# A change to a kernel

A Trainium2 kernel in raw Bass. Each change is traced through the code before it is run; then its result is given, and at the end why.

## The inputs

From the reference program:

~~~python
D_MODEL = 1024
BATCH = 1
SEQ = 512
DEPTH = 2
DEC_BATCH = 8
DEC_SEQ = 16
PAST_LEN = 128
CHUNK = 64
GROUP_W = D_MODEL // 4
HEAD_DIM = 64
N_HEADS_G = GROUP_W // HEAD_DIM
POOL_WINDOWS = (2, 4, 8, 16)
POOL_GW = GROUP_W // len(POOL_WINDOWS)
POOL_STATE = max(POOL_WINDOWS) - 1
CONV_W = 3
RWKV_DECAY_RANK = 32
RWKV_A_RANK = 32
RWKV_GATE_RANK = 64
RWKV_IN = 3 * GROUP_W + RWKV_DECAY_RANK + RWKV_A_RANK + RWKV_GATE_RANK
RWKV_SPLITS = (GROUP_W, 2 * GROUP_W, 3 * GROUP_W, 3 * GROUP_W + RWKV_DECAY_RANK,
               3 * GROUP_W + RWKV_DECAY_RANK + RWKV_A_RANK)
POOL_IN = GROUP_W
CONV_IN = 3 * GROUP_W
SB_IN = 3 * GROUP_W
PROJ_IN = POOL_IN + RWKV_IN + CONV_IN + SB_IN
PROJ_SPLITS = (POOL_IN, POOL_IN + RWKV_IN, POOL_IN + RWKV_IN + CONV_IN)
D_FF = 256 * ((8 * D_MODEL // 3 + 255) // 256)
Q_BLOCK = 128
RMS_EPS = 1e-6
GN_EPS = 64e-5
kernel_name = 'hybrid_stream_encoder_step'
_drawn_inputs = setup_inputs
def setup_inputs(seed: int = 0) -> dict:
    key = jax.random.key(seed)
    kk = jax.random.split(key, 32)
    L, D, G, H, N = DEPTH, D_MODEL, GROUP_W, N_HEADS_G, HEAD_DIM
    def nrm(i, shape, s):
        return jax.random.normal(kk[i], shape, jnp.float32) * s
    return {
        'x_prompt': nrm(0, (BATCH, SEQ, D), 1.0),
        'x_sample': nrm(1, (DEC_BATCH, DEC_SEQ, D), 1.0),
        'cache_sb_k': nrm(2, (L, DEC_BATCH, PAST_LEN, H, N), 1.0),
        'cache_sb_v': nrm(3, (L, DEC_BATCH, PAST_LEN, H, N), 1.0),
        'state_wkv': nrm(4, (L, DEC_BATCH, H, N, N), 0.5),
        'state_shift': nrm(5, (L, DEC_BATCH, RWKV_IN), 1.0),
        'state_conv': nrm(6, (L, DEC_BATCH, CONV_W - 1, G), 1.0),
        'state_pool': nrm(7, (L, DEC_BATCH, POOL_STATE, G), 1.0),
        'norm_g': 1.0 + nrm(8, (L, 6, D), 0.05),
        'ffn_w_gate': nrm(9, (L, 2, D, D_FF), D ** -0.5),
        'ffn_w_up': nrm(10, (L, 2, D, D_FF), D ** -0.5),
        'ffn_w_down': nrm(11, (L, 2, D_FF, D), D_FF ** -0.5),
        'w_in': nrm(12, (L, D, PROJ_IN), D ** -0.5),
        'w_out': nrm(13, (L, D, D), D ** -0.5),
        'pool_w': nrm(14, (L, len(POOL_WINDOWS), POOL_GW, POOL_GW), POOL_GW ** -0.5),
        'pool_scale': 1.0 + nrm(15, (L, G), 0.1),
        'rwkv_mu': jax.random.uniform(kk[16], (L, RWKV_IN), jnp.float32),
        'rwkv_w0': jax.random.uniform(kk[17], (L, G), jnp.float32, -6.0, -1.0),
        'rwkv_w2': nrm(18, (L, RWKV_DECAY_RANK, G), 0.1),
        'rwkv_a0': nrm(19, (L, G), 0.1),
        'rwkv_a2': nrm(20, (L, RWKV_A_RANK, G), 0.1),
        'rwkv_g2': nrm(21, (L, RWKV_GATE_RANK, G), RWKV_GATE_RANK ** -0.5),
        'rwkv_k_k': 1.0 + nrm(22, (L, G), 0.1),
        'rwkv_k_a': 1.0 + nrm(23, (L, G), 0.1),
        'rwkv_r_k': nrm(24, (L, H, N), 0.1),
        'rwkv_ln_w': 1.0 + nrm(25, (L, G), 0.05),
        'rwkv_ln_b': nrm(26, (L, G), 0.02),
        'conv_w': nrm(27, (L, CONV_W, G), CONV_W ** -0.5),
    }
def setup_inputs(seed=0):
    import zlib
    import numpy as np
    out = dict(_drawn_inputs(seed))
    spreads = {}
    factors = {'rwkv_ln_w': 3.159, 'rwkv_ln_b': 7.579}
    for name, (base, spread) in spreads.items():
        noise = np.random.default_rng([zlib.crc32(name.encode()), seed]).standard_normal(out[name].shape)
        drawn = base * np.exp(spread * noise) if base else spread * noise
        out[name] = __import__('jax').numpy.asarray(drawn.astype(out[name].dtype))
    for name, factor in factors.items():
        out[name] = (out[name] * factor).astype(out[name].dtype)
    return out
~~~

## The kernel

This version passes the check below. Parts that the changes do not touch are left out, as marked.

~~~python
import math
from contextlib import ExitStack
import concourse.bass as bass
from concourse import mybir
from concourse.alu_op_type import AluOpType as ALU
F32 = mybir.dt.float32
F32R = mybir.dt.float32r
ACT = mybir.ActivationFunctionType
P = 128
DEPTH, D, TP, NSTR, TS, PAST = 2, 1024, 512, 8, 16, 128
T = TP + NSTR * TS
TT = T // P
PT = TP // P
GROUPS = (slice(0, 384), slice(384, T))
GROUP_TILES = ((0, 1, 2), (3, 4))
DC = D // P
# ... lines 17 to 19 left out
FF = 2816
FT = FF // P
# ... lines 22 to 26 left out
SLOTS = 8
NSLOT = 4
# ... lines 29 to 33 left out
W_SB = [19, 20, 17, 18, 15, 16]
SB_FIRST = 15
W_CONV = [9, 10, 11, 12, 13, 14]
# ... lines 37 to 39 left out
DECAY_AT, A_AT, GATE_AT, KK_AT, BONUS_AT, TAILS_AT, V_AT, POOL_AT, K_AT = 5, 6, 7, 8, 10, 16, 18, 18, 19
DOWN_CUTS = [(0, 7), (7, 14), (14, 22)]
# ... lines 42 to 48 stand in the diff
    VEC[_n] = (sum(c for _, c in VEC.values()), _c)
# ... lines 50 to 63 left out
        at, n = CON[name]
# ... lines 65 to 128 left out
def build(nc, io):
    es = ExitStack()
    with es:
        sems = {}
        def sem(name):
            name = STEP_OF[name][0] if name in STEP_OF else name
            if name not in sems:
                sems[name] = es.enter_context(nc.semaphore(name))
            return sems[name]
        def sb(name, shape, dt=F32, stack=es):
            return stack.enter_context(nc.sbuf_tensor(name, shape, dt))
        XT = sb("xT", [P, DC, T])
        WHI = [sb(f"w_hi{s}", [P, SLOTS, P], F32R) for s in range(NSLOT)]
        WLO, RAW = [], []
# ... lines 143 to 147 left out
        scope = ExitStack()
# ... lines 149 to 151 left out
        ACC = sb("square_sums", [P, T])
# ... lines 153 to 158 left out
        scope = ExitStack()
        H = sb("h_split", [P, DC, 2, T], F32R, scope)
        scope.close()
        scope = ExitStack()
        Y = sb("y", [P, DC, T], stack=scope)
        scope.close()
        scope = ExitStack()
        KCT = sb("k_cacheT", [P, GC, NSTR, PAST], stack=scope)
        scope.close()
        scope = ExitStack()
# ... lines 169 to 172 left out
        scope = ExitStack()
# ... lines 174 to 176 left out
        scope = ExitStack()
        sb("h_front_again", [P, 2 * 2 * T], stack=scope)
        scope.close()
        scope = ExitStack()
        sb("h_front_once_more", [P, 2 * 2 * T], stack=scope)
        RULE_ROWS = sb("rule_rows", [P, 2 * TT, G], stack=scope)
# ... lines 183 to 189 stand in the diff
        VROWS = [sb(f"vec_rows{l}", [NV, P], stack=scope) for l in range(DEPTH)]
        scope.close()
        scope = ExitStack()
        sb("xs_front", [P, (RC - 1) * T], stack=scope)
        SEER = sb("see_masks", [P, 3, P], F32R, scope)
        scope.close()
        scope = ExitStack()
        YM = sb("y_mixer", [P, DC, T], stack=scope)
        scope.close()
        scope = ExitStack()
# ... lines 200 to 204 left out
        SBQ = sb("sb_qkv", [P, 6, T], stack=mix)
# ... lines 206 to 209 left out
        GA = sb("gate", [P, GC, T], stack=mix)
# ... lines 211 to 213 left out
        scope = ExitStack()
# ... lines 215 to 221 left out
        CV = sb("conv_in", [P, 6, T], stack=scope)
        scope.close()
        scope = ExitStack()
# ... lines 225 to 229 left out
        scope = ExitStack()
# ... lines 231 to 250 left out
        PS = es.enter_context(nc.psum_tensor("ps", [P, 8, 512], F32))
        PSF = PS[:].rearrange("p b n -> p (b n)")
        def pset(q):
            return PSF[:, q * 1024 + 128:q * 1024 + 128 + T]
        def psetg(q, g):
            return PSF[:, q * 1024 + 128 + GROUPS[g].start:q * 1024 + 128 + GROUPS[g].stop]
        def psets(q):
# ... lines 258 to 265 stand in the diff
        RESET = BV[:, 1, :]
        SBF = SBQ[:].rearrange("p s t -> p (s t)")
        at = 3 * T
# ... lines 269 to 316 left out
        def ffn_block(l, f):
            return l * LAYER_BLOCKS + f * (FFN_BLOCKS + NW + DC)
        def in_block(l):
            return l * LAYER_BLOCKS + FFN_BLOCKS
        def out_block(l):
# ... lines 322 to 327 stand in the diff
        def late_tiles(e):
            return (5, 6) if e % 3 == 1 else (6,)
        def late_set(m):
            return 3 if m == 5 else m % 2
# ... lines 332 to 344 left out
        w_gu_v = [io[n].rearrange("l f (c p) n -> l f p c n", p=P) for n in ("ffn_w_gate", "ffn_w_up")]
        w_dn_v = io["ffn_w_down"].rearrange("l f (c p) n -> l f p c n", p=P)
        @block.sync
        def _(sp):
            def load_block(b, src, n=SLOTS, later=0):
                s, u = b % NSLOT, b // NSLOT
                if u:
                    sp.wait_ge(sem(f"block_used{s}"), u + later)
                    sp.sem_inc(sem("slot_seen"), 1)
# ... lines 354 to 363 stand in the diff
                        sp.sem_inc(sem("slot_seen"), 1)
                        sp.dma_start(RAW[s][:], w_gu_v[q % 2][l, f, :, :, bass.ds((i * 2 + q // 2) * P, P)]).then_inc(sem(f"raw_loaded{s}"), 16)
                for m in range(DC):
                    for b, (r0, r1) in enumerate(DOWN_CUTS):
                        load_block(down_block(l, f, m, b), w_dn_v[l, f, :, r0:r1, m * P:(m + 1) * P], r1 - r0)
# ... lines 369 to 378 left out
            for l in range(DEPTH):
# ... lines 380 to 382 left out
                for t, w in enumerate(W_TILES):
# ... lines 384 to 393 left out
                    if t == 5:
                        sp.wait_ge(sem("state_placed"), nth(l, "state_placed"))
                        for dst, name in ((RESET, "reset"), (ICNT[:].rearrange("p g n -> p (g n)"), "icnt"), (IW[:], "iw")):
                            at, n = CON[name]
                            sp.dma_start(dst, io["consts"][:, at:at + n]).then_inc(sem("tables_loaded"), 16)
# ... lines 399 to 441 left out
            for i in range(TT):
# ... lines 443 to 446 left out
                dst = io["y_prompt"][0, i * P:(i + 1) * P, :] if i < PT else io["y_sample"].rearrange("b t n -> (b t) n")
                sp.dma_start(dst, IO[:, i, :]).then_inc(sem("y_stored"), 16)
# ... lines 449 to 453 left out
        def _(pool):
            def low(b, n=SLOTS, later=0):
                s, u = b % NSLOT, b // NSLOT
                pool.wait_ge(sem(f"hi_ready{s}"), u + 1 + later)
                nc.gpsimd.tensor_tensor(WLO[s][:, 0:n], RAW[s][:, 0:n], WHI[s][:, 0:n].bitcast(F32), ALU.subtract).then_inc(sem(f"lo_ready{s}"), 1)
# ... lines 459 to 462 left out
            def cross(p):
                b0 = first_block(p)
                for q in range(3):
                    low(b0 + q)
                for k in range(1, DC):
                    add_squares(p, 0, k)
                    if k == 4:
# ... lines 470 to 479 stand in the diff
            for l in range(DEPTH):
# ... lines 481 to 483 left out
                for t in range(4, NW + 3):
                    low(in_block(l) + t)
# ... lines 486 to 504 left out
        def _(act):
            A = nc.scalar.activation
            def round_weights(b, n=SLOTS, later=0):
                s, u = b % NSLOT, b // NSLOT
                act.wait_ge(sem(f"raw_loaded{s}"), 16 * (u + 1 + later))
                A(WHI[s][:, 0:n], RAW[s][:, 0:n], ACT.Copy).then_inc(sem(f"hi_ready{s}"), 1)
            def round_down(l, f, q):
                if q < len(DOWN_CUTS) * DC:
                    m, b = divmod(q, len(DOWN_CUTS))
                    r0, r1 = DOWN_CUTS[b]
                    round_weights(down_block(l, f, m, b), r1 - r0)
            def after_use(b):
                act.wait_ge(sem(f"block_used{b % NSLOT}"), b // NSLOT + 1)
            def x_high(p, g, k):
# ... lines 519 to 521 left out
                A(H[:, c, 0, GROUPS[g]], XT[:, c, GROUPS[g]], ACT.Copy, scale=vec(l, "norm_g", 2 * s * DC + c)).then_inc(sem(f"h_hi{g}"), 1)
            def x_square(p, g, k):
                c = DC - 1 - k
                A(SQ[:, k - 1, GROUPS[g]] if k else ACC[:, GROUPS[g]], XT[:, c, GROUPS[g]], ACT.Square).then_inc(sem(f"squares{g}"), 1)
# ... lines 526 to 541 left out
            def last_copy(e):
                A((YM if e % 3 == 1 else Y)[:, DC - 1, GROUPS[1]], psetg(1, 1), ACT.Copy).then_inc(sem("y7_copied"), 1)
            def post_root(e, g):
                half = e % 3 != 1
                act.wait_ge(sem(f"norm_sums{g}"), 2 * e + 2)
                A(GCOLS[g], POST_SUMS[g], ACT.Sqrt, bias=EPSC[:, 1:2] if half else EPSC[:, 0:1], scale=(4.0 if half else 1.0) / D).then_inc(sem(f"norm_root{g}"), 1)
            def pre_root(p, g):
                act.wait_ge(sem(f"norm_sums{g}"), 2 * p + 1)
                A(GCOLS[g], PRE_SUMS[g], ACT.Sqrt, bias=EPSC[:, 0:1], scale=1.0 / D).then_inc(sem(f"norm_root{g}"), 1)
# ... lines 551 to 597 left out
            def y_square(e, m):
                act.wait_ge(sem("y_copied"), copies_before(e) + m + 1)
# ... lines 600 to 634 stand in the diff
                    y_square(e, m)
                for b in range(3):
                    round_down(l, f, 21 + b)
# ... lines 638 to 825 left out
        def _(dve):
# ... lines 827 to 836 left out
            def after_use(b):
                dve.wait_ge(sem(f"block_used{b % NSLOT}"), b // NSLOT + 1)
# ... lines 839 to 849 left out
            def cross(p):
# ... lines 851 to 872 left out
                    V.scalar_tensor_tensor(out=XT[:, c, GROUPS[g]], in0=TMP[g][n], scalar=vec(l0, "norm_g", (2 * s0 + 1) * DC + c),
                                           in1=XT[:, c, GROUPS[g]], op0=ALU.mult, op1=ALU.add).then_inc(sem(f"x_ready{g}"), 1)
# ... lines 875 to 887 left out
                def h_low(g, k):
                    c = DC - 1 - k
                    dve.wait_ge(sem(f"h_hi{g}"), p * DC + k + 1)
                    V.scalar_tensor_tensor(out=H[:, c, 1, GROUPS[g]], in0=XT[:, c, GROUPS[g]], scalar=vec(l1, "norm_g", 2 * s1 * DC + c),
                                           in1=H[:, c, 0, GROUPS[g]].bitcast(F32), op0=ALU.mult, op1=ALU.subtract).then_inc(sem(f"h_ready{g}"), 1)
# ... lines 893 to 914 left out
                        V.scalar_tensor_tensor(out=Yb[:, c, GROUPS[1]], in0=Yb[:, c, GROUPS[1]], scalar=vec(l0, "norm_g", (2 * s0 + 1) * DC + c),
                                               in1=POST_SPREAD[1], op0=ALU.mult, op1=ALU.mult).then_inc(sem("last_terms"), 1)
# ... lines 917 to 939 left out
                pre_rstd(1)
# ... lines 941 to 969 stand in the diff
            V.memset(EPSC[:, 2:3], GN_EPS)
# ... lines 971 to 988 left out
            for l in range(DEPTH):
# ... lines 990 to 992 left out
                def u_evac(t):
# ... lines 994 to 996 left out
                    if w in W_RWKV or w in W_POOL:
# ... lines 998 to 1000 left out
                        V.tensor_tensor(ds[:, c, :, pre:], by_stream(src[:, TP:T]), by_stream(ACC[:, TP:T]), ALU.mult).then_inc(sem("u_out"), 1)
                    else:
                        dst = SBQ[:, w - SB_FIRST, :] if w in W_SB else CV[:, w - W_CONV[0], :]
                        V.tensor_tensor(dst, src, ACC[:], ALU.mult).then_inc(sem("u_out"), 1)
# ... lines 1005 to 1308 left out
                invert(slice(0, PT * NH)).then_inc(sem("inverse_rows"), 1)
# ... lines 1310 to 1320 left out
                invert(slice(PT * NH, TT * NH)).then_inc(sem("sample_inverse_rows"), 1)
# ... lines 1322 to 1332 left out
        def _(pe):
# ... lines 1334 to 1336 left out
            def busy(bank, n):
                for _ in range(n):
                    MM(PS[:, bank, 0:2 * P], IDENT, CONS[:, 0:2 * P], start=True, stop=True, skip_group_check=True)
# ... lines 1340 to 1348 stand in the diff
                return end
            def block_ready(b, later=0):
                pe.wait_ge(sem(f"lo_ready{b % NSLOT}"), b // NSLOT + 1 + later)
            def used(end, b):
                end.then_inc(sem(f"block_used{b % NSLOT}"), 1)
            def token_sums(out, g, bufs):
                for n, src in enumerate(bufs):
                    for k, i in enumerate(GROUP_TILES[g]):
                        end = MM(out[:, k:k + 1], src[:, i * P:(i + 1) * P], ONES[:, 0:1], start=n == 0 and k == 0, stop=n == len(bufs) - 1, skip_group_check=True)
                return end
            def post_sums(e, g):
                pe.wait_ge(sem(f"y7_squares{g}"), e + 1)
                token_sums(POST_SUMS[g], g, (ACC, SGB)).then_inc(sem(f"norm_sums{g}"), 1)
            def post_spread(e, g):
                pe.wait_ge(sem(f"norm_diag{g}"), 2 * e + 2)
                MM(POST_SPREAD[g], ONES, ACC[:, GROUPS[g]], start=True, stop=True).then_inc(sem(f"norm_spread{g}"), 1)
            def pre_sums(p, g):
                pe.wait_ge(sem(f"squares_summed{g}"), (p + 1) * (DC - 1))
                token_sums(PRE_SUMS[g], g, (ACC,)).then_inc(sem(f"norm_sums{g}"), 1)
# ... lines 1368 to 1372 left out
            def cross(p):
                e, b0 = p - 1, first_block(p)
                def part(g, q, k, w, j):
# ... lines 1376 to 1378 left out
                def high_ready(q):
                    pe.wait_ge(sem(f"hi_ready{(b0 + q) % NSLOT}"), (b0 + q) // NSLOT + 1)
# ... lines 1381 to 1420 left out
                for k in range(DC):
                    h_low(1, k)
                    for q in range(3):
                        end = part(1, q, k, 0, 1)
                        if k == DC - 1:
# ... lines 1426 to 1432 stand in the diff
                        pre_spread(p, 0)
                    if c == 4:
                        pre_spread(p, 1)
                used(end, b0 + 3)
# ... lines 1437 to 1452 stand in the diff
                        pe.wait_ge(sem("y_copied"), copies_before(e) + m - 1)
# ... lines 1454 to 1462 stand in the diff
                    blk, (r0, r1) = down_block(l, f, m, b), DOWN_CUTS[b]
                    for r in range(r0, r1):
                        yield r, product(m % 2, blk % NSLOT, r - r0, hidden_row(r), g, r == 0, r == FT - 1)
                m, last = DC - 2, len(DOWN_CUTS) - 1
                pe.wait_ge(sem("y_copied"), copies_before(e) + m - 1)
                for b in range(last):
# ... lines 1469 to 1509 left out
            for l in range(DEPTH):
# ... lines 1511 to 1532 left out
                for t in range(4, NW - 1):
# ... lines 1534 to 1536 left out
                    if t == V_AT:
                        block_ready(in_block(l) + t)
                        for c in range(DC):
                            if c == DC // 2:
                                pe.wait_ge(sem("tails_out"), nth(l, "tails_out"))
                                for i in range(TT):
                                    for g in range(GC):
# ... lines 1544 to 1550 stand in the diff
                    if t == DECAY_AT:
                        pe.wait_ge(sem("mix_inputs_loaded"), (l + 1) * 7 * 16)
# ... lines 1553 to 1680 left out
                block_ready(in_block(l) + t)
                pe.wait_ge(sem("u_out"), l * NW + t - 1)
                order = (2, 3, 6, 7, 0, 1, 4, 5)
                for c in order:
                    if c == order[2]:
# ... lines 1686 to 1692 stand in the diff
                for it in range(UNITS + 1):
# ... lines 1694 to 1868 left out
                for p, k, within, steps in rule_slots():
                    intra(p, k, within)
                    for t, c, part in steps:
                        chain(t, c, part)
                b0 = out_block(l)
# ... lines 1874 to 1880 stand in the diff
                pe.wait_ge(sem("yr_out"), l * (CHUNKS + 1) + CHUNKS)
# ... lines 1882 to 1937 left out
                out_chunks(1, others[2:])
# ... lines 1939 to 1945 stand in the diff
                        for e in range(2):
# ... lines 1947 to 1953 left out
                for m in range(2, 5):
                    pe.wait_ge(sem("y_copied"), copies_before(e) + m - 1)
                    whole(m % 2, b0 + m)
                pe.wait_ge(sem("sample_state_out"), nth(l, "sample_state_out"))
                for m in (5, 6, 7):
                    if m > 5:
# ... lines 1960 to 1970 stand in the diff
                            post_sums(e, 0)
# ... lines 1972 to 2010 left out
def kernel(**inputs):
# ... lines 2012 to 2016 left out
    for name in _INS:
        a = _np.ascontiguousarray(inputs[name])
        arrays[f"in_{name}"] = a
        io[name] = nc.dram_tensor(f"in_{name}", a.shape, mybir.dt.from_np(a.dtype), kind="ExternalInput").ap()
    arrays["in_consts"] = constants(_np)
    io["consts"] = nc.dram_tensor("in_consts", (P, NCON), F32, kind="ExternalInput").ap()
    for name, shape in _OUTS:
        io[name] = nc.dram_tensor(f"out_{name}", shape, F32, kind="ExternalOutput").ap()
# ... lines 2025 to 2027 left out
~~~

## The check

Each version is built for the chip and then run in the instruction-level simulator with its race detector on. The run must end, and the outputs must be finite and agree with the reference within bounds. A version can fail by a data race, a semaphore race, a deadlock, NaN or inf, wrong values, a read of memory that it has not written, or a refusal by the build. The simulator fills memory that was never written with NaN and refuses most reads of bytes that still belong to an earlier tile.

## Change 1, to the kernel above

~~~diff
--- before.py
+++ after.py
@@ -42,7 +42,11 @@
 GU_BLOCKS = 2 * FT
 FFN_BLOCKS = GU_BLOCKS + len(DOWN_CUTS) * DC
 LAYER_BLOCKS = 2 * FFN_BLOCKS + NW + DC
-LAST_ROW = FT - 1
+WINO_FROM = 4
+WINO = FT - WINO_FROM
+NHALF = T // 2
+KHALF = DC // 2
+HI_TURNED, HI_EXTRA = 12, 4
 VEC = {}
 for _n, _c in (("norm_g", 6 * DC), ("pool_scale", GC), ("mu", RC), ("w0", GC), ("a0", GC), ("k_k", GC),
                ("k_a", GC), ("r_k", GC), ("ln_w", GC), ("ln_b", GC), ("conv_w", CONV_W * GC)):
@@ -183,7 +187,27 @@
         scope.close()
         sb("h_region", [P, 2 * DC * T])
         scope = ExitStack()
-        HID = sb("hidden_split", [P, LAST_ROW, 2, T], F32R, scope)
+        HU = sb("hidden", [P, FT, T], stack=scope)
+        TURNED_RAW = sb("token_sums_raw", [P, 3, KHALF, 2, NHALF], stack=scope)
+        XRAW = sb("weight_sums_raw", [P, 3, KHALF, P], stack=scope)
+        scope.close()
+        scope = ExitStack()
+        HLO = sb("hidden_lo", [P, FT, T], F32R, scope)
+        TS_ = sb("token_sums", [P, 3, KHALF, 2, NHALF], F32R, scope)
+        XLO = sb("weight_sums_lo", [P, 3, KHALF, P], F32R, scope)
+        XHI = sb("weight_sums_hi", [P, 3, KHALF, P], F32R, scope)
+        P1S = sb("first_product", [P, NHALF], stack=scope)
+        U2S = sb("second_sum", [P, NHALF], stack=scope)
+        U3S = sb("third_sum", [P, NHALF], stack=scope)
+        scope.close()
+        scope = ExitStack()
+        sb("hidden_kept", [P, FT, T], stack=scope)
+        HI_T = sb("hidden_hi", [P, HI_TURNED, T], F32R, scope)
+        HI_X = sb("hidden_hi_more", [P, HI_EXTRA, T], F32R, scope)
+        scope.close()
+        scope = ExitStack()
+        sb("hidden_before", [P, 16, T], stack=scope)
+        T4RAW = sb("fourth_sum_raw", [P, KHALF, NHALF], stack=scope)
         scope.close()
         scope = ExitStack()
         IO = sb("token_rows", [P, TT, D], stack=scope)
@@ -258,8 +282,35 @@
             return PSF[:, q * 1024:(q + 2) * 1024].rearrange("p (g n) -> p g n", g=2)[:, :, 128:128 + T]
         def vec(l, name, c):
             return LVS[l][:, VEC[name][0] + c:VEC[name][0] + c + 1]
+        def hidden_high(r):
+            if r < HI_TURNED:
+                return HI_T[:, r, :]
+            r -= HI_TURNED
+            if r < HI_EXTRA:
+                return HI_X[:, r, :]
+            r -= HI_EXTRA
+            return H[:, KHALF + r // 2, r % 2, :]
         def hidden_row(r):
-            return H[:, DC - 1] if r == LAST_ROW else HID[:, r]
+            return hidden_high(r), HLO[:, r, :]
+        def chunk(c):
+            return H[:, c, 0, :], H[:, c, 1, :]
+        SECOND, FIRST, THIRD = range(3)
+        X1, X2, X4 = range(3)
+        FRONT, REAR = slice(0, KHALF), slice(KHALF, DC)
+        EARLY, LATE = slice(0, NHALF), slice(NHALF, T)
+        def bank(c, k):
+            return PS[:, 4 * (c % 2) + k, 0:NHALF]
+        A_, C_, D_, B_ = range(4)
+        def two_banks(c, k):
+            at = 4 * (c % 2) + k
+            return PS[:, at:at + 2, 0:NHALF]
+        def weight_bank(c, k):
+            return PS[:, 4 * (c % 2) + k, :].rearrange("p (c n) -> p c n", n=P)
+        def by_half(ap):
+            return ap.rearrange("p (h n) -> p h n", h=2)
+        TBANKS = PS[:, 4:8, 0:NHALF]
+        def weight_slots(n, c):
+            return [(ffn_block(*divmod(n, 2)) + 2 * c + q) % NSLOT for q in (0, 1)]
         SGB, HB = SCR[:, 0, :], SCR[:, 1, :]
         STIN = BV[:].rearrange("p g t -> p (g t)")[:, 0:RWKV_IN]
         STIN2 = KK[:].rearrange("p g t -> p (g t)")
@@ -322,6 +373,10 @@
             return in_block(l) + NW
         def down_block(l, f, m, b):
             return ffn_block(l, f) + GU_BLOCKS + m * len(DOWN_CUTS) + b
+        def pair_count(n, i, c):
+            return i * 2 + (n * WINO + c - WINO_FROM)
+        def pair_blocks(n, i, c):
+            return [i + ((ffn_block(*divmod(n, 2)) + 2 * c + q) // NSLOT + 1) for q in (0, 1)]
         def tile_end(e, m):
             l, s = divmod(e, 3)
             return out_block(l) + m if s == 1 else down_block(l, s // 2, m, len(DOWN_CUTS) - 1)
@@ -354,10 +409,13 @@
                 sp.dma_start(RAW[s][:, 0:n, :], src).then_inc(sem(f"raw_loaded{s}"), 16)
             def load_pair(l, f, i, qs=range(4)):
                 for q in qs:
-                    load_block(ffn_block(l, f) + q, w_gu_v[q % 2][l, f, :, :, (q // 2) * P:(q // 2 + 1) * P])
+                    j = i * 2 + q // 2
+                    load_block(ffn_block(l, f) + 4 * i + q, w_gu_v[q % 2][l, f, :, :, j * P:(j + 1) * P])
             def load_ffn(l, f):
-                with sp.Fori(1, FT // 2) as i:
-                    for q in range(4):
+                for i in range(1, WINO_FROM // 2 + 1):
+                    load_pair(l, f, i)
+                with sp.Fori(WINO_FROM // 2 + 1, FT // 2) as i:
+                    for q in (1, 0, 3, 2):
                         b = ffn_block(l, f) + q
                         s, u = b % NSLOT, b // NSLOT
                         sp.wait_ge(sem(f"block_used{s}"), u + i)
@@ -470,10 +528,28 @@
                         low(b0 + 3)
                 for k in range(1, DC):
                     add_squares(p, 1, k)
+            def low_half(s, part):
+                return nc.gpsimd.tensor_tensor(WLO[s][:, part], RAW[s][:, part], WHI[s][:, part].bitcast(F32), ALU.subtract)
+            def sums_low(n, i, c):
+                k, (ug, uu) = pair_count(n, i, c) + 1, pair_blocks(n, i, c)
+                gate, up = weight_slots(n, c)
+                pool.wait_ge(sem(f"hi_ready{gate}"), ug)
+                pool.wait_ge(sem("second_weights"), k)
+                low_half(gate, FRONT).then_inc(sem("front_low"), 1)
+                pool.wait_ge(sem(f"hi_ready{up}"), uu)
+                nc.gpsimd.tensor_tensor(WLO[up][:], RAW[up][:], WHI[up][:].bitcast(F32), ALU.subtract).then_inc(sem(f"lo_ready{up}"), 1)
+                pool.wait_ge(sem("fourth_high"), k)
+                nc.gpsimd.tensor_tensor(XLO[:, X4], XRAW[:, X4], XHI[:, X4].bitcast(F32), ALU.subtract).then_inc(sem("fourth_low"), 1)
+                low_half(gate, REAR).then_inc(sem(f"lo_ready{gate}"), 1)
             def ffn(l, f):
-                with pool.Fori(1, FT // 2) as i:
-                    for q in range(4):
-                        low(ffn_block(l, f) + q, SLOTS, i)
+                n = l * 2 + f
+                for q in range(4, 2 * WINO_FROM):
+                    low(ffn_block(l, f) + q)
+                sums_low(n, WINO_FROM // 2, 0)
+                sums_low(n, WINO_FROM // 2, 1)
+                with pool.Fori(WINO_FROM // 2, FT // 2 - 1) as i:
+                    for c in (2, 3):
+                        sums_low(n, i, c)
                 for m in range(DC):
                     for b, (r0, r1) in enumerate(DOWN_CUTS):
                         low(down_block(l, f, m, b), r1 - r0)
@@ -600,35 +676,93 @@
                 if m >= 2:
                     act.wait_ge(sem("y_added"), adds_before(e) + m - 1)
                 A(SGB if m else ACC[:], (YM if e % 3 == 1 else Y)[:, m, :], ACT.Square).then_inc(sem("y_squares"), 1)
-            def gate_up(n, b0, i, jj, last=False):
-                j = i * 2 + jj
-                first = isinstance(i, int) and j == 0
-                round_next(b0, 4 if first else 2 * jj + 3, i)
-                act.wait_ge(sem("gate_scaled"), j + (n * FT + 1))
+            def silu(n, j):
+                act.wait_ge(sem("gate_scaled"), n * FT + j + 1)
                 A(SGB, SGB, ACT.Silu).then_inc(sem("silu"), 1)
+            def base_second(n, l, f):
+                act.wait_ge(sem("up_scaled"), n * FT + 2)
+                for c in range(KHALF):
+                    end = A(TBANKS[:, c], XT[:, c, LATE], ACT.Copy, scale=vec(l, "norm_g", 4 * f * DC + c))
+                end.then_inc(sem("token_base"), 1)
+            def token_highs(n):
+                act.wait_ge(sem("token_sums"), 3 * n + 1)
+                A(TS_[:, FIRST, :, 0, :], TURNED_RAW[:, FIRST, :, 1, :], ACT.Copy).then_inc(sem("token_highs"), 1)
+                act.wait_ge(sem("token_sums"), 3 * n + 2)
+                A(TS_[:, THIRD, :, 0, :], TBANKS, ACT.Copy).then_inc(sem("token_highs"), 1)
+                A(TS_[:, SECOND, :, 0, :], TURNED_RAW[:, SECOND, :, 1, :], ACT.Copy).then_inc(sem("token_highs"), 1)
+            def fourth_high(n, l, f):
+                act.wait_ge(sem("token_sums"), 3 * n + 3)
+                after_use(ffn_block(l, f) + 7)
+                A(H[:, FRONT, 0, LATE], T4RAW[:], ACT.Copy).then_inc(sem("token_fourth_high"), 1)
+            def pair_silu(n, i, c):
+                act.wait_ge(sem("gate_scaled"), i * 2 + (n * FT + c + 1))
+                A(two_banks(c, A_), two_banks(c, A_), ACT.Silu).then_inc(sem("silu"), 1)
+            def first_kept(n, i, c):
+                act.wait_ge(sem("p1_in"), pair_count(n, i, c) + 1)
+                A(P1S[:], bank(c, A_), ACT.Copy).then_inc(sem("p1_kept"), 1)
+            def sums_high(n, i, c, first=False):
+                k, (ug, uu) = pair_count(n, i, c) + 1, pair_blocks(n, i, c)
+                gate, up = weight_slots(n, c)
+                act.wait_ge(sem(f"raw_loaded{up}"), uu * 16)
+                act.wait_ge(sem("up_scaled"), i * 2 + (n * FT + c - 1))
+                A(weight_bank(c, B_), RAW[up][:, FRONT], ACT.Copy).then_inc(sem("a21_copied"), 1)
+                act.wait_ge(sem(f"raw_loaded{gate}"), ug * 16)
+                A(WHI[gate][:], RAW[gate][:], ACT.Copy).then_inc(sem(f"hi_ready{gate}"), 1)
+                act.wait_ge(sem("third_weights"), k)
+                A(WHI[up][:], RAW[up][:], ACT.Copy).then_inc(sem(f"hi_ready{up}"), 1)
+                act.wait_ge(sem("second_weights"), k)
                 if not first:
-                    round_next(b0, 2 * jj + 4, i)
-                act.wait_ge(sem("hidden"), j + (n * FT + 1))
-                A(H[:, DC - 1, 0, :] if last else HID[:, j, 0, :], HB, ACT.Copy).then_inc(sem("hidden_hi"), 1)
-            def round_next(b0, q, i):
-                if isinstance(i, int):
-                    b = i * 4 + q
-                    if b < GU_BLOCKS:
-                        round_weights(b0 + b)
-                    else:
-                        m, c = divmod(b - GU_BLOCKS, len(DOWN_CUTS))
-                        round_weights(b0 + b, DOWN_CUTS[c][1] - DOWN_CUTS[c][0])
-                else:
-                    round_weights(b0 + q, SLOTS, i)
+                    act.wait_ge(sem("p5_in"), k - 1)
+                A(XHI[:, X1], weight_bank(c, B_), ACT.Copy).then_inc(sem("extra_highs"), 1)
+                if not first:
+                    act.wait_ge(sem("p6_in"), k - 1)
+                A(XHI[:, X2], weight_bank(c, D_), ACT.Copy).then_inc(sem("extra_highs"), 1)
+                act.wait_ge(sem("fourth_weights"), k)
+                A(XHI[:, X4], XRAW[:, X4], ACT.Copy).then_inc(sem("fourth_high"), 1)
+            def row_high(n, r):
+                act.wait_ge(sem("hidden"), n * FT + r + 1)
+                A(hidden_high(r), HU[:, r, :], ACT.Copy).then_inc(sem("hidden_hi"), 1)
             def ffn(l, f):
-                n, b0, e = l * 2 + f, ffn_block(l, f), l * 3 + 2 * f
-                for jj in (0, 1):
-                    gate_up(n, b0, 0, jj)
-                with act.Fori(1, FT // 2 - 1) as i:
-                    for jj in (0, 1):
-                        gate_up(n, b0, i, jj)
-                gate_up(n, b0, FT // 2 - 1, 0)
-                gate_up(n, b0, FT // 2 - 1, 1, True)
+                n, b0, e, i0 = l * 2 + f, ffn_block(l, f), l * 3 + 2 * f, WINO_FROM // 2
+                round_weights(b0 + 4)
+                silu(n, 0)
+                round_weights(b0 + 5)
+                base_second(n, l, f)
+                silu(n, 1)
+                round_weights(b0 + 6)
+                token_highs(n)
+                round_weights(b0 + 7)
+                silu(n, 2)
+                sums_high(n, i0, 0, True)
+                silu(n, 3)
+                fourth_high(n, l, f)
+                first_kept(n, i0, 0)
+                sums_high(n, i0, 1)
+                with act.Fori(i0, FT // 2 - 1) as i:
+                    for c in (1, 2):
+                        pair_silu(n, i, c - 1)
+                        first_kept(n, i, c)
+                        sums_high(n, i, c + 1)
+                i, w = FT // 2 - 1, (n + 1) * WINO
+                pair_silu(n, i, 0)
+                first_kept(n, i, 1)
+                act.wait_ge(sem("p6_in"), w)
+                for r in range(4):
+                    row_high(n, r)
+                round_down(l, f, 0)
+                act.wait_ge(sem("p5_in"), w)
+                for r in range(4, 8):
+                    row_high(n, r)
+                round_down(l, f, 1)
+                act.wait_ge(sem("p7_in"), w)
+                for r in range(8, HI_TURNED):
+                    row_high(n, r)
+                pair_silu(n, i, 1)
+                act.wait_ge(sem("p3_in"), w)
+                for r in range(HI_TURNED, FT):
+                    if r == 17:
+                        round_down(l, f, 2)
+                    row_high(n, r)
                 for m in range(6):
                     for b in range(3):
                         round_down(l, f, m * 3 + 3 + b)
@@ -941,29 +1075,140 @@
                 rstd_kept(0)
                 rstd_kept(1)
                 fence()
-            def gate_up(n, b0, i, jj, last=False):
-                j = i * 2 + jj
+            def gate_up(n, b0, j):
                 for k, (dst, name) in enumerate(((SGB, "gate_scaled"), (HB, "up_scaled"))):
-                    b = b0 + 2 * jj + k
-                    dve.wait_ge(sem(f"block_used{b % NSLOT}"), i + (b // NSLOT + 1))
-                    V.tensor_tensor(dst, pset(2 * jj + k), ACC[:], ALU.mult).then_inc(sem(name), 1)
+                    after_use(b0 + 2 * j + k)
+                    V.tensor_tensor(dst, pset(2 * (j % 2) + k), ACC[:], ALU.mult).then_inc(sem(name), 1)
                 fence()
-                dve.wait_ge(sem("silu"), j + (n * FT + 1))
-                V.tensor_tensor(HB, HB, SGB, ALU.mult)
+            def gated(n, j):
+                dve.wait_ge(sem("silu"), n * FT + j + 1)
+                V.tensor_tensor(HU[:, j, :], HB, SGB, ALU.mult)
                 fence().then_inc(sem("hidden"), 1)
-                dve.wait_ge(sem("hidden_hi"), j + (n * FT + 1))
-                lo, hi = (H[:, DC - 1, 1, :], H[:, DC - 1, 0, :]) if last else (HID[:, j, 1, :], HID[:, j, 0, :])
-                V.tensor_tensor(lo, HB, hi.bitcast(F32), ALU.subtract)
+            def token_sums(n, l, f):
+                g = [vec(l, "norm_g", 4 * f * DC + c) for c in range(DC)]
+                dve.wait_ge(sem("token_base"), n + 1)
+                for c in range(KHALF):
+                    V.scalar_tensor_tensor(out=TURNED_RAW[:, FIRST, c, 1, :], in0=XT[:, c, EARLY], scalar=g[c], in1=TBANKS[:, c], op0=ALU.mult, op1=ALU.subtract)
+                fence().then_inc(sem("token_sums"), 1)
+                for c in range(KHALF):
+                    V.scalar_tensor_tensor(out=TBANKS[:, c], in0=XT[:, KHALF + c, LATE], scalar=g[KHALF + c], in1=TBANKS[:, c], op0=ALU.mult, op1=ALU.subtract)
+                fence()
+                for c in range(KHALF):
+                    V.scalar_tensor_tensor(out=TURNED_RAW[:, SECOND, c, 1, :], in0=XT[:, c, EARLY], scalar=g[c], in1=TBANKS[:, c], op0=ALU.mult, op1=ALU.add)
+                fence().then_inc(sem("token_sums"), 1)
+                gated(n, 1)
+                for c in range(KHALF):
+                    V.scalar_tensor_tensor(out=T4RAW[:, c, :], in0=XT[:, KHALF + c, EARLY], scalar=g[KHALF + c], in1=TURNED_RAW[:, SECOND, c, 1, :], op0=ALU.mult, op1=ALU.subtract)
+                fence().then_inc(sem("token_sums"), 1)
+                dve.wait_ge(sem("token_highs"), 3 * n + 2)
+                V.tensor_tensor(TS_[:, THIRD, :, 1, :], TBANKS, TS_[:, THIRD, :, 0, :].bitcast(F32), ALU.subtract)
+                fence().then_inc(sem("token_banks_read"), 1)
+                V.tensor_tensor(TS_[:, FIRST, :, 1, :], TURNED_RAW[:, FIRST, :, 1, :], TS_[:, FIRST, :, 0, :].bitcast(F32), ALU.subtract)
+                dve.wait_ge(sem("token_highs"), 3 * n + 3)
+                V.tensor_tensor(TS_[:, SECOND, :, 1, :], TURNED_RAW[:, SECOND, :, 1, :], TS_[:, SECOND, :, 0, :].bitcast(F32), ALU.subtract)
+                fence().then_inc(sem("token_lows"), 1)
+            def fourth_low(n):
+                dve.wait_ge(sem("token_fourth_high"), n + 1)
+                V.tensor_tensor(H[:, FRONT, 1, LATE], T4RAW[:], H[:, FRONT, 0, LATE].bitcast(F32), ALU.subtract)
+                fence().then_inc(sem("token_fourth_low"), 1)
+            def pair_gated(n, i, c):
+                dve.wait_ge(sem("silu"), i * 2 + (n * FT + c + 1))
+                V.tensor_tensor(by_half(HU[:, i * 2 + c, :]), two_banks(c, A_), by_half(HB), ALU.mult)
+                fence().then_inc(sem("hidden"), 1)
+            def weight_sums(n, i, c):
+                k, (ug, uu) = pair_count(n, i, c) + 1, pair_blocks(n, i, c)
+                gate, up = weight_slots(n, c)
+                dve.wait_ge(sem("a21_copied"), k)
+                dve.wait_ge(sem(f"raw_loaded{gate}"), ug * 16)
+                V.tensor_tensor(RAW[up][:, FRONT], RAW[gate][:, FRONT], weight_bank(c, B_), ALU.subtract)
+                fence()
+                V.scalar_tensor_tensor(out=weight_bank(c, B_), in0=weight_bank(c, B_), scalar=-1.0, in1=RAW[up][:, REAR], op0=ALU.mult, op1=ALU.subtract)
+                fence().then_inc(sem("third_weights"), 1)
+                V.scalar_tensor_tensor(out=weight_bank(c, D_), in0=weight_bank(c, B_), scalar=-1.0, in1=RAW[gate][:, FRONT], op0=ALU.mult, op1=ALU.subtract)
+                fence().then_inc(sem("second_weights"), 1)
+            def extra_lows(n, i, c):
+                k = pair_count(n, i, c) * 2
+                for x, b in ((X1, B_), (X2, D_)):
+                    dve.wait_ge(sem("extra_highs"), k + x + 1)
+                    V.tensor_tensor(XLO[:, x], weight_bank(c, b), XHI[:, x].bitcast(F32), ALU.subtract).then_inc(sem("extra_lows"), 1)
+            def fourth_weights(n, i, c):
+                V.tensor_tensor(XRAW[:, X4], RAW[weight_slots(n, c)[0]][:, REAR], weight_bank(c, D_), ALU.subtract)
+                fence().then_inc(sem("fourth_weights"), 1)
+            def row_low(n, r):
+                dve.wait_ge(sem("hidden_hi"), n * FT + r + 1)
+                V.tensor_tensor(HLO[:, r, :], HU[:, r, :], hidden_high(r).bitcast(F32), ALU.subtract)
                 fence().then_inc(sem("hidden_split"), 1)
+            def row_lows(n, rows):
+                for r in rows:
+                    row_low(n, r)
+            def second_sum(n, i, c):
+                k = pair_count(n, i, c) + 1
+                dve.wait_ge(sem("p6_in"), k)
+                dve.wait_ge(sem("p1_kept"), k)
+                V.tensor_tensor(U2S[:], bank(c, B_), P1S[:], ALU.add).then_inc(sem("u2_kept"), 1)
+            def third_sum(n, i, c):
+                k = pair_count(n, i, c) + 1
+                dve.wait_ge(sem("p7_in"), k)
+                V.tensor_tensor(U3S[:], bank(c, B_), P1S[:], ALU.add)
+                fence()
+                V.tensor_tensor(bank(c, B_), bank(c, C_), U3S[:], ALU.add).then_inc(sem("c22_made"), 1)
+            def up_out(n, i, c):
+                dve.wait_ge(sem(f"block_used{weight_slots(n, c)[1]}"), pair_blocks(n, i, c)[1])
+                V.tensor_tensor(bank(c, D_), bank(c, D_), U3S[:], ALU.add)
+                fence()
+                V.tensor_tensor(by_half(HB), two_banks(c, D_), by_half(ACC[:]), ALU.mult)
+                fence().then_inc(sem("up_scaled"), 1)
+            def gate_sum(n, i, c):
+                dve.wait_ge(sem("p3_in"), pair_count(n, i, c) + 1)
+                V.tensor_tensor(bank(c, C_), bank(c, C_), U2S[:], ALU.add)
+            def gate_out(n, i, c):
+                fence()
+                dve.wait_ge(sem(f"block_used{weight_slots(n, c)[0]}"), pair_blocks(n, i, c)[0])
+                V.tensor_tensor(two_banks(c, A_), two_banks(c, A_), by_half(ACC[:]), ALU.mult)
+                fence().then_inc(sem("gate_scaled"), 1)
+            def pair_evac(n, i, c, first=False):
+                second_sum(n, i, c)
+                if first:
+                    fourth_low(n)
+                else:
+                    pair_gated(n, i, c - 1)
+                weight_sums(n, i, c + 1)
+                third_sum(n, i, c)
+                extra_lows(n, i, c + 1)
+                up_out(n, i, c)
+                gate_sum(n, i, c)
+                fourth_weights(n, i, c + 1)
+                gate_out(n, i, c)
             def ffn(l, f):
-                n, b0 = l * 2 + f, ffn_block(l, f)
-                for jj in (0, 1):
-                    gate_up(n, b0, 0, jj)
-                with dve.Fori(1, FT // 2 - 1) as i:
-                    for jj in (0, 1):
-                        gate_up(n, b0, i, jj)
-                gate_up(n, b0, FT // 2 - 1, 0)
-                gate_up(n, b0, FT // 2 - 1, 1, True)
+                n, b0, i0 = l * 2 + f, ffn_block(l, f), WINO_FROM // 2
+                gate_up(n, b0, 0)
+                gated(n, 0)
+                gate_up(n, b0, 1)
+                token_sums(n, l, f)
+                gate_up(n, b0, 2)
+                gated(n, 2)
+                weight_sums(n, i0, 0)
+                extra_lows(n, i0, 0)
+                fourth_weights(n, i0, 0)
+                gate_up(n, b0, 3)
+                gated(n, 3)
+                pair_evac(n, i0, 0, True)
+                with dve.Fori(i0, FT // 2 - 1) as i:
+                    for c in (1, 2):
+                        pair_evac(n, i, c)
+                i = FT // 2 - 1
+                second_sum(n, i, 1)
+                pair_gated(n, i, 0)
+                row_lows(n, (0, 1, 2))
+                third_sum(n, i, 1)
+                row_lows(n, (3,))
+                up_out(n, i, 1)
+                row_lows(n, (4, 5, 6))
+                gate_sum(n, i, 1)
+                gate_out(n, i, 1)
+                row_lows(n, (7, 8))
+                pair_gated(n, i, 1)
+                row_lows(n, range(9, FT))
                 y_tiles(l * 3 + 2 * f)
             V.memset(EPSC[:, 0:1], EPS)
             V.memset(EPSC[:, 1:2], 4 * EPS)
@@ -1340,9 +1585,9 @@
             def product(q, s, slot, mov, g, first, last):
                 hi, lo = WHI[s][:, slot, :], WLO[s][:, slot, :]
                 out, cols = psetg(q, g), GROUPS[g]
-                MM(out, hi, mov[:, 0, cols], start=first, stop=False)
-                MM(out, hi, mov[:, 1, cols], start=False, stop=False)
-                return MM(out, lo, mov[:, 0, cols], start=False, stop=last)
+                MM(out, hi, mov[0][:, cols], start=first, stop=False)
+                MM(out, hi, mov[1][:, cols], start=False, stop=False)
+                return MM(out, lo, mov[0][:, cols], start=False, stop=last)
             def products(q, s, slot, mov, first, last):
                 for g in (0, 1):
                     end = product(q, s, slot, mov, g, first, last)
@@ -1426,7 +1671,7 @@
                             used(end, b0 + q)
                 block_ready(b0 + 3)
                 for c in range(DC):
-                    end = products(3, (b0 + 3) % NSLOT, c, H[:, c], c == 0, c == DC - 1)
+                    end = products(3, (b0 + 3) % NSLOT, c, chunk(c), c == 0, c == DC - 1)
                     if c == 1:
                         pre_sums(p, 1)
                     if c == 2:
@@ -1437,16 +1682,51 @@
             def whole(q, b, later=0):
                 block_ready(b, later)
                 for c in range(DC):
-                    end = products(q, b % NSLOT, c, H[:, c], c == 0, c == DC - 1)
+                    end = products(q, b % NSLOT, c, chunk(c), c == 0, c == DC - 1)
                 used(end, b)
+            def half_product(out, hi, lo, mov, first=True, last=True):
+                for c in range(KHALF):
+                    begin, finish = first and c == 0, last and c == KHALF - 1
+                    MM(out, hi[:, c, :], mov[:, c, 0, :], start=begin, stop=False, skip_group_check=True)
+                    MM(out, hi[:, c, :], mov[:, c, 1, :], start=False, stop=False, skip_group_check=True)
+                    end = MM(out, lo[:, c, :], mov[:, c, 0, :], start=False, stop=finish, skip_group_check=True)
+                return end
+            def summed_pair(n, i, c):
+                k, (ug, uu) = pair_count(n, i, c) + 1, pair_blocks(n, i, c)
+                gate, up = weight_slots(n, c)
+                pe.wait_ge(sem("hidden"), i * 2 + (n * FT + c - 1))
+                pe.wait_ge(sem("front_low"), k)
+                half_product(bank(c, A_), WHI[gate][:, FRONT], WLO[gate][:, FRONT], H[:, FRONT, :, EARLY]).then_inc(sem("p1_in"), 1)
+                pe.wait_ge(sem("extra_lows"), k * 2)
+                pe.wait_ge(sem("token_lows"), n + 1)
+                half_product(bank(c, B_), XHI[:, X2], XLO[:, X2], TS_[:, SECOND]).then_inc(sem("p6_in"), 1)
+                half_product(bank(c, C_), XHI[:, X1], XLO[:, X1], TS_[:, FIRST]).then_inc(sem("p5_in"), 1)
+                pe.wait_ge(sem(f"lo_ready{up}"), uu)
+                pe.wait_ge(sem("u2_kept"), k)
+                half_product(bank(c, B_), WHI[up][:, FRONT], WLO[up][:, FRONT], TS_[:, THIRD], first=False).then_inc(sem("p7_in"), 1)
+                pe.wait_ge(sem("fourth_weights"), k)
+                pe.wait_ge(sem("token_fourth_low"), n + 1)
+                half_product(bank(c, D_), WHI[up][:, REAR], WLO[up][:, REAR], H[:, FRONT, :, LATE]).then_inc(sem(f"block_used{up}"), 1)
+                pe.wait_ge(sem(f"lo_ready{gate}"), ug)
+                pe.wait_ge(sem("p1_kept"), k)
+                half_product(bank(c, A_), WHI[gate][:, REAR], WLO[gate][:, REAR], H[:, REAR, :, EARLY], first=False).then_inc(sem(f"block_used{gate}"), 1)
+                pe.wait_ge(sem("fourth_low"), k)
+                pe.wait_ge(sem("c22_made"), k)
+                half_product(bank(c, C_), XHI[:, X4], XLO[:, X4], H[:, REAR, :, LATE], first=False).then_inc(sem("p3_in"), 1)
             def ffn(l, f):
                 n, e, b0 = l * 2 + f, l * 3 + 2 * f, ffn_block(l, f)
-                with pe.Fori(1, FT // 2) as i:
-                    for jj in (0, 1):
-                        pe.wait_ge(sem("gate_scaled"), i * 2 + (n * FT + jj - 1))
-                        whole(2 * jj, b0 + 2 * jj, i)
-                        pe.wait_ge(sem("up_scaled"), i * 2 + (n * FT + jj - 1))
-                        whole(2 * jj + 1, b0 + 2 * jj + 1, i)
+                for j in range(2, WINO_FROM):
+                    pe.wait_ge(sem("gate_scaled"), n * FT + j - 1)
+                    pe.wait_ge(sem("up_scaled"), n * FT + j - 1)
+                    if j == 3:
+                        pe.wait_ge(sem("token_banks_read"), n + 1)
+                    whole(2 * (j % 2), b0 + 2 * j)
+                    whole(2 * (j % 2) + 1, b0 + 2 * j + 1)
+                summed_pair(n, WINO_FROM // 2, 0)
+                with pe.Fori(WINO_FROM // 2, FT // 2 - 1) as i:
+                    for c in (1, 2):
+                        summed_pair(n, i, c)
+                summed_pair(n, FT // 2 - 1, 1)
                 for m in range(DC - 2):
                     pe.wait_ge(sem("up_scaled"), n * FT + FT - 1)
                     if m >= 2:
@@ -1454,9 +1734,9 @@
                     for b, (r0, r1) in enumerate(DOWN_CUTS):
                         blk = down_block(l, f, m, b)
                         block_ready(blk)
-                        if m == 0:
-                            pe.wait_ge(sem("hidden_split"), n * FT + r1)
                         for r in range(r0, r1):
+                            if m == 0:
+                                pe.wait_ge(sem("hidden_split"), n * FT + r + 1)
                             end = products(m % 2, blk % NSLOT, r - r0, hidden_row(r), r == 0, r == FT - 1)
                         used(end, blk)
                 def part(m, b, g):
@@ -1544,7 +1824,7 @@
                                         at = 2048 + (i * GC + g) * P
                                         end = turn(PSF[:, at:at + P], SBQ[:, 4 + g, i * P:(i + 1) * P])
                                 end.then_inc(sem("v_turned"), 1)
-                            end = products(t % 2, (in_block(l) + t) % NSLOT, c, H[:, c], c == 0, c == DC - 1)
+                            end = products(t % 2, (in_block(l) + t) % NSLOT, c, chunk(c), c == 0, c == DC - 1)
                         used(end, in_block(l) + t)
                     else:
                         whole(t % 2, in_block(l) + t)
@@ -1686,7 +1966,7 @@
                         scores(0)
                     if c == order[4]:
                         scores(1)
-                    end = products(t % 2, (in_block(l) + t) % NSLOT, c, H[:, c], c == order[0], c == order[-1])
+                    end = products(t % 2, (in_block(l) + t) % NSLOT, c, chunk(c), c == order[0], c == order[-1])
                     if c == order[3]:
                         end.then_inc(sem("kc_free"), 1)
                 used(end, in_block(l) + t)
@@ -1874,7 +2154,7 @@
                 rule_rows, others = (2, 3), (0, 1, 4, 5, 6, 7)
                 def out_chunks(m, cs):
                     for c in cs:
-                        products(m, (b0 + m) % NSLOT, c, H[:, c], c == others[0], False)
+                        products(m, (b0 + m) % NSLOT, c, chunk(c), c == others[0], False)
                 for g in range(GC):
                     end = turn(PS[:, 0, g * P:(g + 1) * P], TOK[:, 1, 0, g * P:(g + 1) * P])
                 end.then_inc(sem("rhs_in"), 1)
@@ -1939,7 +2219,7 @@
                 pe.wait_ge(sem("mixed"), nth(l, "mixed"))
                 for m in (0, 1):
                     for c in rule_rows:
-                        end = products(m, (b0 + m) % NSLOT, c, H[:, c], False, c == rule_rows[-1])
+                        end = products(m, (b0 + m) % NSLOT, c, chunk(c), False, c == rule_rows[-1])
                     used(end, b0 + m)
                 for b in range(NSTR):
                     for g in range(GC):
@@ -1960,11 +2240,11 @@
                         pe.wait_ge(sem("y_copied"), copies_before(e) + (5 if m == 6 else 4))
                     block_ready(b0 + m)
                     for c in range(DC):
-                        end = product(late_set(m), (b0 + m) % NSLOT, c, H[:, c], 0, c == 0, c == DC - 1)
+                        end = product(late_set(m), (b0 + m) % NSLOT, c, chunk(c), 0, c == 0, c == DC - 1)
                     end.then_inc(sem("first_group"), 1)
                 for m in (5, 6, 7):
                     for c in range(DC):
-                        end = product(late_set(m), (b0 + m) % NSLOT, c, H[:, c], 1, c == 0, c == DC - 1)
+                        end = product(late_set(m), (b0 + m) % NSLOT, c, chunk(c), 1, c == 0, c == DC - 1)
                         if c == DC - 1:
                             used(end, b0 + m)
                         if m == 5 and c == 3:
~~~

### Trace

1. The diff, in order.
 - Constants: `LAST_ROW` goes; `WINO_FROM`=4, `WINO`=18, `NHALF`=320, `KHALF`=4 come.
 - SBUF: `HID` is replaced by four scopes on one base.
 - Helpers: `hidden_high`, `chunk`, `bank`, `two_banks`, `weight_bank`, `TBANKS`, slot and count helpers.
 - Sync: load order and loop bounds.
 - Pool: `sums_low`. ACT: token and weight highs, row highs. DVE: weight sums, evacuation, row lows. PE: `half_product`, `summed_pair`, per-row down waits. Elsewhere `H[:, c]` becomes `chunk(c)`.

2. Space and overlays, in words per partition. Old `HID` was 21*2*640 = 26880. The new largest scope is `HLO` 14080 + `TS_` 7680 + `XLO` 1536 + `XHI` 1536 + 3*320 = 25792, which is smaller. `HLO` lies on `HU`, `TS_` on `TURNED_RAW`, `XLO` on `XRAW`. `HI_T` (7680) lies exactly on `TS_`; `HI_X` (2560) lies on `XLO` and 1024 words of `XHI`. `T4RAW` at 10240..11519 is `HU` rows 16 and 17, written only by j=16 and later, long after `fourth_low` reads it.

3. Is the algebra right? Let gate front/rear be A11/A12, up front/rear A21/A22. `RAW[up]` front becomes A11-A21 = S3. Bank B becomes -A21-A22 = -S1; bank D becomes S1-A11 = S2; X4 is A12-S2 = S4. Token FIRST is B11-B12 = -T1, THIRD B22-B12 = T3, SECOND B11+T3 = T2, `T4RAW` B21-T2 = -T4. The products are P1, P6 = S2T2, P5 = (-S1)(-T1), P7 = S3T3, -P4, P2, P3 = S4B22. Bank A = P1+P2; bank C = P5+P3+U2; bank D = -P4+U3; bank B = P5+U3. These are Winograd's four blocks, and `two_banks(A_)` is gate early/late while `two_banks(D_)` is up early/late.

4. Do the `first=False` products accumulate? The PSUM page of the Trainium skill says a matmul without first_mm adds where the bit is set. P7 follows P6 in bank B, P2 follows P1 in A, P3 follows P5 in C, with only reads between. The DVE overwrite of bank B comes after P7. Engine-made weight sums in B and D are discarded by `start=True`. This closes.

5. Counts. `pair_count(0,2,0)`=0; last, (n=0,i=10,c=1) = 17. `pair_blocks` yields (b0+4i+2c+q)//4+1. Loops for i=2..9 with c=1,2 cover PE j=5..20; the tail takes j=21. Pool covers j=4,5, then 6..21. Sync loads j=2..5 statically and 6..21 in the loop. No pair is missed.

6. Token sums use banks 4..7. `base_second` waits `up_scaled` n*22+2, so `gate_up(1)` has left sets 2 and 3. PE writes those banks again only for j=3, after `token_banks_read`. ACT's THIRD copy reads them after the second `token_sums` increment; DVE reads again after `token_highs` 3n+2, which that copy raises. Both reading at once is excluded.

7. Could T4 overwrite a live `H`? `fourth_high` waits `after_use(b0+7)`, the last full-chunk product. Later products read front early, rear early, rear late, and front late as T4, guarded by `token_fourth_low`. Closed by that wait.

8. PSUM bank conflicts in a middle pair, j=6, banks 0..3. ACT's A21 copy into bank 3 waits `up_scaled`≥5, that is j=4's evacuation. PE's P1 waits `hidden`≥5, so j=4's gate banks were read. P6 overwrites bank 3 after both `extra_lows`, which wait for ACT's reads. P7 waits `u2_kept`; P2 waits `p1_kept`; P4 waits `fourth_weights`, the last read of bank 2; P3 waits `c22_made`. Each DVE read of a PE product waits `p6_in`, `p7_in`, `p3_in` or `block_used`.

9. Is `P1S` overwritten early by `first_kept`, which waits only `p1_in`? P1 of j+1 follows P3 of j on PE, and P3 waited for `c22_made`, after `third_sum` read `P1S`. `U2S` and `U3S` stay on DVE, with fences between.

10. Weight buffers. `RAW[up]` front is overwritten after `a21_copied`; ACT rounds it after `third_weights`. `XLO` X1/X2 writes come after `extra_highs`, which waited `p5_in`/`p6_in` of the previous pair. `XRAW` X4 is written after `gate_sum` waited `p3_in`. A reload waits `block_used`; before P2's increment PE had waited for `fourth_weights`, the last DVE read of `RAW[gate]`.

11. Can it deadlock? For j+1, ACT's a21 copy needs `up_scaled` of j-1 and the loaded slot, both already reached. `extra_highs` then needs P5/P6 of j, which do not depend on DVE's later steps. DVE's `weight_sums(j+1)` precedes `third_sum(j)`, and PE's P7 needs only `u2_kept` and `lo_ready`. In the first pair ACT runs `fourth_high` before `first_kept`, and DVE's `second_sum` waits for `p1_kept` before `fourth_low`; `fourth_high` needs nothing from that. No cycle.

12. The tail. Rows 0-3 land on SECOND after `p6_in`, 4-7 on FIRST after `p5_in`, 8-11 on THIRD after `p7_in`, 12 on after `p3_in` on `XLO`/`XHI` and `H` chunks 4..6. Silu of j=21 comes before row 12, and DVE takes rows 7 and 8 before `pair_gated(21)`; ACT has passed row 11 by then. `round_down(0)` needs slots of j=20, already used. `round_down(2)` needs the gate slot of j=21, used before `p3_in`.

13. Down products write banks 0,1 first. They wait `hidden_split` for row 0, which follows `pair_gated` of j=20. Banks 2,3 follow `up_scaled`≥21. `Y`, assuming its scope starts where `H` does, covers chunks 0..3 only, so rows 16..21 in chunks 4..6 are spared. The x_high wait is in left-out lines; rows are T-aligned, so column groups match those of the old last row.

14. Operands. Every DVE instruction has at most one PSUM tensor input, as the PSUM page requires. Pool touches SBUF only. Outputs in PSUM are fp32 and 320 columns fit one bank.

15. No fault is found on the printed lines. The riskiest access is row highs landing on token and weight sums still being multiplied; the `p6_in`, `p5_in`, `p7_in`, `p3_in` waits at `w` close it. Left are unseen neighbours of the overlay region and the semaphore total. The forecast is that the version passes.

Verdict before the run: it passes the check (chance of passing: 77 in 100).

### Result

The version passed the check. It also gave the right result on a Trainium2 chip.

## Why change 1 passed

A near version failed with a data race:

~~~text
RaceCondition: Single-core race (core 0)
READ(w_raw0) without proper synchronization with prior op WRITE(w_lo0) which is Pool instruction #199, but this READ is only synchronized with Pool instructions through #197.
Prior Instruction I-1245 :  PL TensorTensor wait:S[hi_ready0]>=27 out=[dt.float32r@w_lo0_set:[[1024, 128], [1, 1024]]] in=[dt.float32@w_raw0_set:[[1024, 128], [1, 1024]], dt.float32@w_hi0_set:[[1024, 128], [1, 1024]]] op=AluOpType.subtract  update:S[lo_ready0]++1
[cut]
~~~

From that version to this one (the hunks that bear on the fault; one other is left out):

~~~diff
--- before.py
+++ after.py
@@ -310,6 +310,6 @@
             return ap.rearrange("p (h n) -> p h n", h=2)
         TBANKS = PS[:, 4:8, 0:NHALF]
-        def weight_slots(c):
-            return 2 * (c % 2), 2 * (c % 2) + 1
+        def weight_slots(n, c):
+            return [(ffn_block(*divmod(n, 2)) + 2 * c + q) % NSLOT for q in (0, 1)]
         SGB, HB = SCR[:, 0, :], SCR[:, 1, :]
         STIN = BV[:].rearrange("p g t -> p (g t)")[:, 0:RWKV_IN]
@@ -376,6 +376,6 @@
         def pair_count(n, i, c):
             return i * 2 + (n * WINO + c - WINO_FROM)
-        def pair_block(n, i, c):
-            return i + (ffn_block(*divmod(n, 2)) // NSLOT + c // 2 + 1)
+        def pair_blocks(n, i, c):
+            return [i + ((ffn_block(*divmod(n, 2)) + 2 * c + q) // NSLOT + 1) for q in (0, 1)]
         def tile_end(e, m):
             l, s = divmod(e, 3)
@@ -532,10 +532,10 @@
                 return nc.gpsimd.tensor_tensor(WLO[s][:, part], RAW[s][:, part], WHI[s][:, part].bitcast(F32), ALU.subtract)
             def sums_low(n, i, c):
-                k, u = pair_count(n, i, c) + 1, pair_block(n, i, c)
-                gate, up = weight_slots(c)
-                pool.wait_ge(sem(f"hi_ready{gate}"), u)
+                k, (ug, uu) = pair_count(n, i, c) + 1, pair_blocks(n, i, c)
+                gate, up = weight_slots(n, c)
+                pool.wait_ge(sem(f"hi_ready{gate}"), ug)
                 pool.wait_ge(sem("second_weights"), k)
                 low_half(gate, FRONT).then_inc(sem("front_low"), 1)
-                pool.wait_ge(sem(f"hi_ready{up}"), u)
+                pool.wait_ge(sem(f"hi_ready{up}"), uu)
                 nc.gpsimd.tensor_tensor(WLO[up][:], RAW[up][:], WHI[up][:].bitcast(F32), ALU.subtract).then_inc(sem(f"lo_ready{up}"), 1)
                 pool.wait_ge(sem("fourth_high"), k)
@@ -693,5 +693,5 @@
             def fourth_high(n, l, f):
                 act.wait_ge(sem("token_sums"), 3 * n + 3)
-                act.wait_ge(sem("block_used3"), pair_block(n, 1, 1))
+                after_use(ffn_block(l, f) + 7)
                 A(H[:, FRONT, 0, LATE], T4RAW[:], ACT.Copy).then_inc(sem("token_fourth_high"), 1)
             def pair_silu(n, i, c):
@@ -702,10 +702,10 @@
                 A(P1S[:], bank(c, A_), ACT.Copy).then_inc(sem("p1_kept"), 1)
             def sums_high(n, i, c, first=False):
-                k, u = pair_count(n, i, c) + 1, pair_block(n, i, c)
-                gate, up = weight_slots(c)
-                act.wait_ge(sem(f"raw_loaded{up}"), u * 16)
+                k, (ug, uu) = pair_count(n, i, c) + 1, pair_blocks(n, i, c)
+                gate, up = weight_slots(n, c)
+                act.wait_ge(sem(f"raw_loaded{up}"), uu * 16)
                 act.wait_ge(sem("up_scaled"), i * 2 + (n * FT + c - 1))
                 A(weight_bank(c, B_), RAW[up][:, FRONT], ACT.Copy).then_inc(sem("a21_copied"), 1)
-                act.wait_ge(sem(f"raw_loaded{gate}"), u * 16)
+                act.wait_ge(sem(f"raw_loaded{gate}"), ug * 16)
                 A(WHI[gate][:], RAW[gate][:], ACT.Copy).then_inc(sem(f"hi_ready{gate}"), 1)
                 act.wait_ge(sem("third_weights"), k)
@@ -1117,8 +1117,8 @@
                 fence().then_inc(sem("hidden"), 1)
             def weight_sums(n, i, c):
-                k, u = pair_count(n, i, c) + 1, pair_block(n, i, c)
-                gate, up = weight_slots(c)
+                k, (ug, uu) = pair_count(n, i, c) + 1, pair_blocks(n, i, c)
+                gate, up = weight_slots(n, c)
                 dve.wait_ge(sem("a21_copied"), k)
-                dve.wait_ge(sem(f"raw_loaded{gate}"), u * 16)
+                dve.wait_ge(sem(f"raw_loaded{gate}"), ug * 16)
                 V.tensor_tensor(RAW[up][:, FRONT], RAW[gate][:, FRONT], weight_bank(c, B_), ALU.subtract)
                 fence()
@@ -1133,5 +1133,5 @@
                     V.tensor_tensor(XLO[:, x], weight_bank(c, b), XHI[:, x].bitcast(F32), ALU.subtract).then_inc(sem("extra_lows"), 1)
             def fourth_weights(n, i, c):
-                V.tensor_tensor(XRAW[:, X4], RAW[weight_slots(c)[0]][:, REAR], weight_bank(c, D_), ALU.subtract)
+                V.tensor_tensor(XRAW[:, X4], RAW[weight_slots(n, c)[0]][:, REAR], weight_bank(c, D_), ALU.subtract)
                 fence().then_inc(sem("fourth_weights"), 1)
             def row_low(n, r):
@@ -1154,5 +1154,5 @@
                 V.tensor_tensor(bank(c, B_), bank(c, C_), U3S[:], ALU.add).then_inc(sem("c22_made"), 1)
             def up_out(n, i, c):
-                dve.wait_ge(sem(f"block_used{weight_slots(c)[1]}"), pair_block(n, i, c))
+                dve.wait_ge(sem(f"block_used{weight_slots(n, c)[1]}"), pair_blocks(n, i, c)[1])
                 V.tensor_tensor(bank(c, D_), bank(c, D_), U3S[:], ALU.add)
                 fence()
@@ -1163,6 +1163,6 @@
                 V.tensor_tensor(bank(c, C_), bank(c, C_), U2S[:], ALU.add)
             def gate_out(n, i, c):
-                dve.wait_ge(sem(f"block_used{weight_slots(c)[0]}"), pair_block(n, i, c))
                 fence()
+                dve.wait_ge(sem(f"block_used{weight_slots(n, c)[0]}"), pair_blocks(n, i, c)[0])
                 V.tensor_tensor(two_banks(c, A_), two_banks(c, A_), by_half(ACC[:]), ALU.mult)
                 fence().then_inc(sem("gate_scaled"), 1)
@@ -1693,6 +1693,6 @@
                 return end
             def summed_pair(n, i, c):
-                k, u = pair_count(n, i, c) + 1, pair_block(n, i, c)
-                gate, up = weight_slots(c)
+                k, (ug, uu) = pair_count(n, i, c) + 1, pair_blocks(n, i, c)
+                gate, up = weight_slots(n, c)
                 pe.wait_ge(sem("hidden"), i * 2 + (n * FT + c - 1))
                 pe.wait_ge(sem("front_low"), k)
@@ -1702,5 +1702,5 @@
                 half_product(bank(c, B_), XHI[:, X2], XLO[:, X2], TS_[:, SECOND]).then_inc(sem("p6_in"), 1)
                 half_product(bank(c, C_), XHI[:, X1], XLO[:, X1], TS_[:, FIRST]).then_inc(sem("p5_in"), 1)
-                pe.wait_ge(sem(f"lo_ready{up}"), u)
+                pe.wait_ge(sem(f"lo_ready{up}"), uu)
                 pe.wait_ge(sem("u2_kept"), k)
                 half_product(bank(c, B_), WHI[up][:, FRONT], WLO[up][:, FRONT], TS_[:, THIRD], first=False).then_inc(sem("p7_in"), 1)
@@ -1708,5 +1708,5 @@
                 pe.wait_ge(sem("token_fourth_low"), n + 1)
                 half_product(bank(c, D_), WHI[up][:, REAR], WLO[up][:, REAR], H[:, FRONT, :, LATE]).then_inc(sem(f"block_used{up}"), 1)
-                pe.wait_ge(sem(f"lo_ready{gate}"), u)
+                pe.wait_ge(sem(f"lo_ready{gate}"), ug)
                 pe.wait_ge(sem("p1_kept"), k)
                 half_product(bank(c, A_), WHI[gate][:, REAR], WLO[gate][:, REAR], H[:, REAR, :, EARLY], first=False).then_inc(sem(f"block_used{gate}"), 1)
~~~

The riskiest place is the mapping of each pair to its weight slots, because `ffn_block` is not always a multiple of 4. `PROJ_IN` is 2688, which gives NW = 21, so the four starts are 0, 97, 165 and 262. Modulo 4 they are 0, 1, 1 and 2. This version takes the slot from the block number: `(ffn_block(*divmod(n, 2)) + 2 * c + q) % NSLOT`, with a separate count for gate and up.

The near version used `2 * (c % 2), 2 * (c % 2) + 1`. At n=1 the first summed pair has gate block 105 (slot 1) and up block 106 (slot 2), yet that version took slots 0 and 1 with count 27. Slot 0's 27th use is block 104, the up block of j=3. The message's Pool subtract fits `low(ffn_block(l, f) + q)` at q=7: it covers all 1024 columns, waits `hi_ready0`>=27 and raises `lo_ready0`.

The reader is not named. It is likely `weight_sums` or the `RAW[gate]` rounding, whose `raw_loaded0` wait block 104's own load already satisfies. A write of `w_lo0` meeting a read of `w_raw0` suggests shared bytes; the allocation lines are left out.

The rule, that an access needs a wait ordering it after the other engine's write, comes from the message. The near version on a chip: not run.

The trace in hindsight. Step 5 came closest: it has the right count, `(b0+4i+2c+q)//4+1`, and the right trips. It never computed a slot at n=1, where the near version broke, so the outcome was reached without testing the deciding line.

Step 11 is false in "the loaded slot, both already reached". ACT's preceding `pair_silu` implies the slot was released, but the reload may still be in flight, which is why `raw_loaded` is waited for. No cycle follows from that.

Step 10 considers reloads and DVE's writes to RAW, but not Pool's write of WLO over RAW, which the message suggests. Step 13 rests on left-out lines for the x_high wait. The pass settles that doubt and the overlay doubt of step 15 for the simulator and this chip run.

To carry over. When code moves from a block number to a fixed slot formula, compute slot and use count for every starting block, not only the first, since here 0, 97, 165 and 262 differ modulo 4.
